# A change to a kernel

A Trainium2 kernel in Tile. Each change is traced through the code before it is run; then its result is given, and at the end why.

## The inputs

From the reference program:

~~~python
D_MODEL = 2048
BATCH = 1
SEQ = 256
DEPTH = 1
CTX_LEN = 256
GRID_W = 64
SSD_EXPAND = 2
D_SSD = SSD_EXPAND * D_MODEL
SSD_HEADDIM = 64
SSD_HEADS = D_SSD // SSD_HEADDIM
SSD_GROUPS = 8
SSD_STATE = 128
SSD_CONV = 5
SSD_CHUNK = 128
GN = SSD_GROUPS * SSD_STATE
D_SC = D_MODEL
SC_CONV = 3
PEER_HEADS = 8
PEER_NKEYS = 128
PEER_EXPERTS = PEER_NKEYS * PEER_NKEYS
PEER_TOPK = 16
PEER_DKEY = 256
PEER_DHALF = PEER_DKEY // 2
PEER_BLOCK = 128
N_ADA = 6
EPS = 1e-6
N_XBC = D_SSD + 2 * GN
OFF_DT = N_XBC
OFF_Z = OFF_DT + 2 * SSD_HEADS
OFF_SC = OFF_Z + D_SSD
OFF_GATE = OFF_SC + 3 * D_SC
N_IN = OFF_GATE + 2 * D_MODEL
kernel_name = "hybrid_ssd_shortconv_peer_dit_block"
_drawn_inputs = setup_inputs
def setup_inputs(seed: int = 0) -> dict:
    key = jax.random.key(seed)
    ks = jax.random.split(key, 24)
    def nrm(k, shape, s):
        return jax.random.normal(k, shape, jnp.float32) * s
    dt0 = jnp.exp(jax.random.uniform(ks[10], (DEPTH, 2, SSD_HEADS), jnp.float32,
                                     math.log(1e-3), math.log(1e-1)))
    return {
        "x": nrm(ks[0], (BATCH, SEQ, D_MODEL), 1.0),
        "c": nrm(ks[1], (BATCH, D_MODEL), 1.0),
        "ctx": nrm(ks[2], (BATCH, CTX_LEN, D_MODEL), 1.0),
        "c_ctx": nrm(ks[3], (D_MODEL,), 1.0),
        "w_ada": nrm(ks[4], (DEPTH, D_MODEL, N_ADA * D_MODEL), D_MODEL ** -0.5),
        "b_ada": nrm(ks[5], (DEPTH, N_ADA * D_MODEL), 0.02),
        "norm1_g": 1.0 + nrm(ks[6], (DEPTH, D_MODEL), 0.02),
        "norm2_g": 1.0 + nrm(ks[7], (DEPTH, D_MODEL), 0.02),
        "w_in": nrm(ks[8], (DEPTH, D_MODEL, N_IN), D_MODEL ** -0.5),
        "ssd_conv_w": nrm(ks[9], (DEPTH, SSD_CONV, N_XBC), SSD_CONV ** -0.5),
        "ssd_conv_b": nrm(ks[11], (DEPTH, N_XBC), 0.02),
        "ssd_dt_bias": dt0 + jnp.log(-jnp.expm1(-dt0)),
        "ssd_A_log": jnp.log(jax.random.uniform(ks[12], (DEPTH, 2, SSD_HEADS), jnp.float32, 1.0, 16.0)),
        "ssd_D": 1.0 + nrm(ks[13], (DEPTH, SSD_HEADS), 0.02),
        "ssd_norm_g": 1.0 + nrm(ks[14], (DEPTH, D_SSD), 0.02),
        "ssd_w_out": nrm(ks[15], (DEPTH, D_SSD, D_MODEL), D_SSD ** -0.5),
        "sc_conv_w": nrm(ks[16], (DEPTH, SC_CONV, D_SC), SC_CONV ** -0.5),
        "sc_w_out": nrm(ks[17], (DEPTH, D_SC, D_MODEL), D_SC ** -0.5),
        "w_o": nrm(ks[18], (DEPTH, D_MODEL, D_MODEL), D_MODEL ** -0.5),
        "peer_w_q": nrm(ks[19], (DEPTH, D_MODEL, PEER_HEADS * PEER_DKEY), D_MODEL ** -0.5),
        "peer_keys": nrm(ks[20], (DEPTH, PEER_HEADS, 2, PEER_NKEYS, PEER_DHALF), PEER_DHALF ** -0.5),
        "peer_u": nrm(ks[21], (DEPTH, PEER_EXPERTS, D_MODEL), D_MODEL ** -0.5),
        "peer_v": nrm(ks[22], (DEPTH, PEER_EXPERTS, D_MODEL), PEER_HEADS ** -0.5),
        "final_g": 1.0 + nrm(ks[23], (D_MODEL,), 0.02),
    }
def setup_inputs(seed=0):
    import zlib
    import numpy as np
    out = dict(_drawn_inputs(seed))
    spreads = {}
    factors = {'ctx': 15.551,
     'norm2_g': 3.73,
     'ssd_conv_b': 6.087,
     'ssd_D': 23.569,
     'ssd_norm_g': 5.535,
     'final_g': 24.971,
     'c_ctx': 2.676}
    for name, (base, spread) in spreads.items():
        noise = np.random.default_rng([zlib.crc32(name.encode()), seed]).standard_normal(out[name].shape)
        drawn = base * np.exp(spread * noise) if base else spread * noise
        out[name] = __import__('jax').numpy.asarray(drawn.astype(out[name].dtype))
    for name, factor in factors.items():
        out[name] = (out[name] * factor).astype(out[name].dtype)
    return out
~~~

## The kernel

This version passes the check below. Parts that the changes do not touch are left out, as marked.

~~~python
from collections import deque
from contextlib import ExitStack
import concourse.bass as bass
import concourse.tile as tile
from concourse import mybir
from concourse._compat import with_exitstack
F32 = mybir.dt.float32
# ... lines 8 to 13 stand in the diff
DRAM = bass.MemoryType.DRAM
PSUM = bass.MemoryType.PSUM
D = 2048
NT = 16
L = 256
# ... lines 19 to 24 stand in the diff
@with_exitstack
def block_kernel(ctx: ExitStack, tc: tile.TileContext, a, out):
    nc = tc.nc
    V, S, P = nc.vector, nc.scalar, nc.tensor
    ctx.enter_context(tc.manual_schedule())
    def pool(name, side=None, space=None):
        kw = dict(name=name, bufs=1, reuse_waits="tile")
        if space is not None:
            return tc.alloc_tile_pool(name=name, bufs=1, space=space)
        if side:
            kw["side"] = side
        return tc.alloc_tile_pool(**kw)
    consts = pool("consts")
    upool = pool("units")
    psum = pool("psum", space=PSUM)
    dram = pool("dram", space=DRAM)
    live = [consts, upool, psum, dram]
    def bank(tag, bufs):
        return psum.tile([128, 512], F32, name=tag, bufs=bufs)
    par = consts.tile([128, NPAR], F32, name="par")
    nc.sync.dma_start(par, a["par"])
    pc, o = {}, 0
    for name, n in _PAR:
        pc[name] = par[:, o:o + n]
        o += n
    dbc = consts.tile([128, 64], F32, name="dbc")
    nc.sync.dma_start(dbc, a["dvec"].to_broadcast([128, 64]))
    jp = consts.tile([128, 128], I32, name="jp")
    nc.gpsimd.iota(jp, pattern=[[1, 128]], base=0, channel_multiplier=-1)
    ident = consts.tile([128, 128], F32, name="ident")
    V.tensor_scalar(ident, jp, 0.0, None, op0=OP.is_equal)
    maskf = consts.tile([128, 128], F32, name="maskf")
    V.tensor_scalar(maskf, jp, 0.0, None, op0=OP.is_ge)
    maskb = consts.tile([128, 128], F32, name="maskb")
    V.tensor_scalar(maskb, jp, 0.0, None, op0=OP.is_le)
# ... lines 60 to 74 left out
    sides = [deque(), deque()]
    credit = [0.0, 0.0]
    def later(k, f):
        due.setdefault(step[0] + k, []).append(f)
    def quarter(w=1.0):
        step[0] += 1
        for f in due.pop(step[0], []):
            f()
        for i, q in enumerate(sides):
            credit[i] += w
            while q and credit[i] > 0:
                try:
                    credit[i] -= next(q[0]) or 1
                except StopIteration:
                    q.popleft()
            if not q:
                credit[i] = min(credit[i], 0.0)
    def drain():
        while due or any(sides):
            quarter(4.0)
    def load(u, hf):
        r = upool.tile([128, 8, 128], F32, name="raw", bufs=6)
        nc.sync.dma_start(r, u["src"][:, 8 * hf:8 * hf + 8, :])
        u["raw"][hf] = r
    def split(u, hf):
        wp, nb = u.get("ring", (upool, 4))
        wh = wp.tile([128, 8, 128], F32R, name="wh", bufs=nb)
        wl = wp.tile([128, 8, 128], F32R, name="wl", bufs=nb)
        S.activation(wh, u["raw"][hf], AF.Copy)
# ... lines 104 to 113 stand in the diff
        ps = u["ps"]() if "ps" in u else bank("pu", 3)
        u["out"] = ps
        w = u["w"]
        seq = [(w[c // 8][0][:, c % 8, :], x(c, n)) for c in range(16) for x in (rh, rl)]
        seq += [(w[c // 8][1][:, c % 8, :], rh(c, n)) for c in range(16)]
        product(seq, ps[:, :n], u.get("first", True), u.get("last", True), n / 256)
    def run(us):
        loads = [(u, hf) for u in us for hf in range(2)]
        splits = deque(x for x in loads if "nosplit" not in x[0])
        used = [False] * len(loads)
        number = {(id(u), hf): n for n, (u, hf) in enumerate(loads)}
        nl = 0
# ... lines 126 to 142 left out
        yield
        for u in us:
            if "nosplit" in u:
# ... lines 146 to 149 left out
                later(3, dots)
# ... lines 151 to 159 left out
    def split_act(h, l, src):
        S.activation(h, src, AF.Copy)
        V.tensor_sub(l, src, h.bitcast(F32))
    def rsqrt_mean(dst, sq, n, wk, count, tag):
        nb = n // 128
        pt = bank(*tag)
        for b in range(nb):
            P.matmul(pt[:, b:b + 1], sq[:, 128 * b:128 * b + 128], ones[:, 0:1], start=True, stop=True)
        r = wk.tile([128, 3, 4], F32, name="rs", bufs=1)
        v, s, q = (r[:, i, 0:nb] for i in range(3))
        V.tensor_scalar(v, pt[:, 0:nb], 1.0 / count, EPS, op0=OP.mult, op1=OP.add)
# ... lines 171 to 174 left out
        V.tensor_scalar(s, s, -0.5, 1.5, op0=OP.mult, op1=OP.add)
        V.tensor_mul(q, q, s)
        pb = bank(*tag)
        for b in range(nb):
            P.matmul(pb[:, 128 * b:128 * b + 128], q[:, b:b + 1].to_broadcast([128, 128]), ident,
                     start=True, stop=True)
        S.activation(dst, pb[:, 0:n], AF.Copy)
    hpool = pool("hpool", side="right")
    live.append(hpool)
    hh = hpool.tile([128, NT, 512], F32R, name="hh")
# ... lines 185 to 187 left out
    S.activation(th, ccol, AF.Tanh, scale=0.5)
    sc32 = st.tile([128, 32], F32, name="sc32")
    V.scalar_tensor_tensor(sc32, th, 1.0, ccol, op0=OP.add, op1=OP.mult)
# ... lines 191 to 195 left out
    for i, src in enumerate((schh[:, 0:16], scll[:, 0:16], schh[:, 16:32], scll[:, 16:32])):
        V.tensor_copy(s4[:, :, 32 * i:32 * i + 32],
                      src.bitcast(F32)[:, :, None].to_broadcast([128, 16, 32]))
    rstd = st.tile([128, 512], F32, name="rstd")
    am = st.tile([128, 2, 16, 2], F32, name="am")
    xk, hlt, kw, kb = {}, {}, {}, []
    ada = [dict(src=a["wada0"][j, hf], raw=[None, None], w=[None, None]) for j in range(NT) for hf in range(2)]
    for n, u in enumerate(ada):
# ... lines 204 to 207 left out
    def x_load(c):
        xk[c] = hpool.tile([128, 512], F32, name="xh", bufs=17)
        nc.sync.dma_start(xk[c], a["xc"][c])
# ... lines 211 to 219 left out
    def ada_mm(j):
        ps = bank("st", 1)
        for hf in range(2):
            u = ada[2 * j + hf]
            for c in range(8):
                wh, wl = (w.rearrange("p (a b) n -> p a (b n)", b=2)[:, c % 4, :] for w in u["w"][c // 4])
                lhs = s4[:, 8 * hf + c, :]
                P.matmul(ps[:, 0:256], lhs, wh, start=hf == 0 and c == 0, stop=False)
                P.matmul(ps[:, 0:256], lhs, wl, start=False, stop=hf == 1 and c == 7)
        row = st.tile([128, 256], F32, name="row", bufs=2)
        S.activation(row, ps[:, 0:256], AF.Copy)
        return row
    def ada_cols(j, row):
        pt = bank("tr", 1)
        for s in range(2):
            P.matmul(pt[:, 2 * s:2 * s + 2], row[:, 128 * s:128 * s + 128], sel, start=True, stop=True)
        for s in range(2):
            b = pc["bada"][:, 16 * s + j:16 * s + j + 1]
            V.tensor_scalar(am[:, s, j, :], pt[:, 2 * s:2 * s + 2], b, None, op0=OP.add)
        V.tensor_scalar(am[:, 1, j, :], am[:, 1, j, :], 1.0, pc["n1g"][:, j:j + 1], op0=OP.add, op1=OP.mult)
    def x_norm(j):
        V.tensor_mul(xk[j], xk[j], rstd)
    def mod(j):
        x = xk[j]
        for w in range(2):
            t = x[:, 256 * w:256 * w + 256]
            S.activation(t, t, AF.Identity, scale=am[:, 1, j, w:w + 1], bias=am[:, 0, j, w:w + 1])
        hlt[j] = hpool.tile([128, 512], F32R, name="xh", bufs=17)
        split_act(hh[:, j, :], hlt[j], x)
    def k_mm(j):
        h, l = kw[j // 2]
        for i in range(NKO):
            o = kb[i]
            P.matmul(o, h[:, j % 2, i, :], hh[:, j, :], start=j == 0, stop=False)
            P.matmul(o, h[:, j % 2, i, :], hlt[j], start=False, stop=False)
            P.matmul(o, l[:, j % 2, i, :], hh[:, j, :], start=False, stop=j == NT - 1)
    def startup(main):
# ... lines 257 to 262 left out
        for c in range(NT):
            sq = st.tile([128, 512], F32, name="sq", bufs=2)
            S.activation(sqs if c == 0 else sq, xk[c], AF.Square)
            if c:
                V.tensor_add(sqs, sqs, sq)
        rsqrt_mean(rstd, sqs, 512, st, D, ("tr", 1))
        kb.extend([bank("pu", 3) for _ in range(3)] + [bank("y", 2) for _ in range(NKO - 3)])
        for j in range(NT + 3):
# ... lines 271 to 278 left out
            if j == NT - 1:
                next(main)
# ... lines 281 to 291 left out
    def h_rhs():
        return (lambda c, n: hh[:, c, 0:n]), (lambda c, n: hlt[c][:, 0:n])
    def win(t, n, epi, **kw):
        return dict(src=a["win"][t], n=n, epi=epi, rhs=h_rhs, **kw)
    tk = {}
    rows_d = dram.tile([128, 2, L], F32, name="rows_d")
    dec_d = dram.tile([128], F32, name="dec_d")
    yz_d = dram.tile([32, 128, L], F32, name="yz_d")
    def dt_work(ps):
        g = gw[0]
        t = {k: g.tile([128, 512], F32, name="wx", bufs=3) for k in ("u", "e", "d")}
        t["q"] = g.tile([128, 512], F32, name="t")
        da = g.tile([128, 2, 512], F32, name="h0")
        we = g.tile([128, 2, 512], F32, name="h1")
# ... lines 306 to 327 stand in the diff
        acc = t["acc"]
        f, b = slice(0, 64), slice(64, 128)
        for lo, hi in ((0, 128), (128, 256), (256, 512)):
            V.tensor_tensor_scan(acc[f, lo:hi], ones[f, 0:hi - lo], t["q"][f, lo:hi], 0.0,
                                 op0=OP.mult, op1=OP.add)
# ... lines 333 to 339 stand in the diff
        V.tensor_copy(tot[f, 1:2], acc[f, 127:128])
        V.tensor_copy(tot[b, 1:2], acc[b, 128:129])
        wc = we[:, 0]
        S.activation(wc[:, 0:256], acc[:, 256:512], AF.Exp, scale=-1.0, bias=tot[:, 0:1])
        S.activation(wc[f, 256:384], acc[f, 0:128], AF.Exp, scale=-1.0, bias=tot[f, 1:2])
        S.activation(wc[b, 256:384], acc[b, 128:256], AF.Exp, scale=-1.0, bias=tot[b, 1:2])
        V.tensor_mul(wc[:, 0:256], wc[:, 0:256], t["dt"][:, 256:512])
        V.tensor_mul(wc[f, 256:384], wc[f, 256:384], t["dt"][f, 0:128])
        V.tensor_mul(wc[b, 256:384], wc[b, 256:384], t["dt"][b, 128:256])
        dec = small[:, 3:4]
        S.activation(dec, tot[:, 1:2], AF.Exp)
        nc.gpsimd.dma_start(dec_d.rearrange("(p o) -> p o", o=1), dec)
        ea = we[:, 1, 0:L]
# ... lines 353 to 359 stand in the diff
        yield 4
        for srcs, o in (((acc[:, 0:128], acc[:, 128:256], t["dt"][:, 0:128], t["dt"][:, 128:256]), 0),
                        ((wc[:, 0:128], wc[:, 128:256], wc[:, 256:384]), 4)):
            pt = bank("tr", 1)
            for i, s in enumerate(srcs):
# ... lines 365 to 371 stand in the diff
        S.activation(dst[:, :n], ps[:, :n], AF.Identity, scale=convw[:, t, 2:3], bias=convb[:, t:t + 1])
        dv = dst[:, :n].rearrange("p (s l) -> p s l", l=L)
        pv = ps[:, :n].rearrange("p (s l) -> p s l", l=L)
        for k in (0, 1, 3, 4):
            d = k - 2
            lo, hi = max(0, -d), min(L, L - d)
            V.scalar_tensor_tensor(dv[:, :, lo:hi], pv[:, :, lo + d:hi + d], convw[:, t, k:k + 1],
                                   dv[:, :, lo:hi], op0=OP.mult, op1=OP.add)
        def silu():
# ... lines 381 to 387 stand in the diff
            s, w = G[g], gw[0]
            if k == 0:
                s["xl"] = w.tile([128, 2, 512], F32, name="xl", bufs=2)
                s["xk"] = w.tile([128, 2, 512], F32, name="xk", bufs=1)
            x = w.tile([128, 512], F32, name="cacc", bufs=2)
            conv(u["out"], 4 * g + k, 512, x)
            def tr():
                pt = bank("tr", 1)
                for i in range(4):
                    P.transpose(pt[:, 128 * i:128 * i + 128], x[:, 128 * i:128 * i + 128], ident)
# ... lines 398 to 404 stand in the diff
            s, w = G[g], gw[0]
            s["b"] = w.tile([128, 512], F32, name="bc")
            conv(u["out"], 32 + g, 512, s["b"])
            def tr():
                pt = bank("tr", 1)
                for i in range(4):
# ... lines 411 to 433 stand in the diff
        s, w = G[g], gw[0]
        tok = tk["tok"]
# ... lines 436 to 456 stand in the diff
                     s["c"][:, 128 * c:128 * c + 128], start=True, stop=True)
        cb = w.tile([128, 2, 2, 128], F32, name="cb")
        for d, m in enumerate((maskf, maskb)):
            V.tensor_mul(cb[:, d], pcb[:, 0:256].rearrange("p (c i) -> p c i", c=2),
                         m[:, None, :].to_broadcast([128, 2, 128]))
        yield
        h0 = w.tile([128, 2, 512], F32, name="h0")
        h1 = w.tile([128, 2, 512], F32, name="h1")
        def wx(d, src, t):
            o = w.tile([128, 512], F32, name="wx", bufs=3)
            V.tensor_mul(x8(o), x8(src), tok[:, t, col(d)][:, :, None].to_broadcast([128, 8, 64]))
            return o
        def seg(q):
            lt = w.tile([128, 2, L], F32, name="lt", bufs=2)
            h = 8 * g + q
            for d in range(2):
                for c in range(2):
                    S.activation(lt[:, d, 128 * c:128 * c + 128], rb[q][:, d, 128 * c:128 * c + 128], AF.Relu,
                                 scale=-1.0, bias=tok[:, c, 64 * d + h:64 * d + h + 1])
            S.activation(lt, lt, AF.Exp, scale=-1.0)
            return lt
        wt = {}
        def weight(q, lt):
            h = 8 * g + q
            for d in range(2):
                for c in range(2):
                    V.scalar_tensor_tensor(lt[:, d, 128 * c:128 * c + 128], lt[:, d, 128 * c:128 * c + 128],
                                           tok[:, 2 + c, 64 * d + h:64 * d + h + 1], cb[:, d, c, :],
                                           op0=OP.mult, op1=OP.mult)
            o = w.tile([128, L], F32, name="wt", bufs=3)
            V.tensor_add(o, lt[:, 0, :], lt[:, 1, :])
            V.scalar_tensor_tensor(o.rearrange("p (c i) -> p c i", c=2),
                                   ident[:, None, :].to_broadcast([128, 2, 128]), dbc[:, h:h + 1],
                                   o.rearrange("p (c i) -> p c i", c=2), op0=OP.mult, op1=OP.add)
            wt[q] = o
        yp = {}
        def intra(q):
# ... lines 494 to 496 left out
            for c in range(2):
                P.matmul(yp[p][64 * i:64 * i + 64, 128 * c:128 * c + 128],
                         s["xl"][:, c, 64 * q:64 * q + 64], wt[q][:, 128 * c:128 * c + 128],
                         start=True, stop=True)
        def inter(p):
            pi = bank("in", 1)
            cs = slice(128 * p, 128 * p + 128)
            for d in range(2):
                for c in range(2):
                    hs = h0 if c == d else h1
                    P.matmul(pi[:, 256 * d + 128 * c:256 * d + 128 * c + 128], hs[:, d, cs],
                             s["c"][:, 128 * c:128 * c + 128], start=True, stop=True)
            t = w.tile([128, 2, L], F32, name="t", bufs=1)
            V.tensor_mul(t, pi.rearrange("p (d l) -> p d l", d=2), eb[p])
# ... lines 511 to 521 stand in the diff
            ps = bank("st", 1)
# ... lines 523 to 529 stand in the diff
                o0 = wx(1, s["xk"][:, 0], 4)
                o1 = wx(1, s["xk"][:, 1], 5)
            V.tensor_mul(x8(h1[:, d]), x8(h0[:, d]), tk["dec"][:, col(d)][:, :, None].to_broadcast([128, 8, 64]))
            V.tensor_add(h1[:, d], h1[:, d], ps2)
            lt[d] = seg(d)
            yield 3
        for q in range(10):
# ... lines 537 to 544 stand in the diff
                yield 1
                if q >= 8:
                    yield 4
# ... lines 548 to 555 stand in the diff
            for i in range(2):
                r = u["raw"][i].rearrange("p a b -> p (a b)")
                V.scalar_tensor_tensor(r, r, 1.0, srow[0][:, 1024 * i:1024 * i + 1024], op0=OP.mult, op1=OP.mult,
                                       accum_out=moda[:, t, i:i + 1])
        return dict(src=a["wada1"][t].rearrange("p (a b) -> p a b", b=128), mm=mm, nosplit=True)
    srow = [None]
    nada = iter(range(64))
    groups = []
    for g in range(NG):
# ... lines 565 to 574 stand in the diff
        sp = pool("srowp", side="right")
# ... lines 576 to 590 stand in the diff
        C["pl"] = p = pool("mid")
        C["gate"] = p.tile([128, NT, L], F32, name="gate")
        C["ysc"] = p.tile([128, NT, L], F32, name="ysc")
    def scc_epi(u):
        C["cs"] = gw[0].tile([128, 512], F32, name="tanh", bufs=1)[:, 0:256]
# ... lines 596 to 603 stand in the diff
            V.scalar_tensor_tensor(ov[:, :, 1:], tv[:, :, :63], scw[:, j, 0:1], ov[:, :, 1:],
                                   op0=OP.mult, op1=OP.add)
            V.scalar_tensor_tensor(ov[:, :, :63], tv[:, :, 1:], scw[:, j, 2:3], ov[:, :, :63],
                                   op0=OP.mult, op1=OP.add)
        return f
    def scb_epi(j):
        def f(u):
            o = C["acc"]
            V.tensor_mul(o, o, u["out"][:, 0:256])
            split_act(hh[:, j, 256:512], hlt[j][:, 256:512], o)
        return f
    def half_rhs(k):
        def f():
            o = slice(256 * k, 256 * k + 256)
            return (lambda c, n: hh[:, c, o]), (lambda c, n: hlt[c][:, o])
        return f
    def scout_epi(j):
        def f(u):
            S.activation(C["ysc"][:, j, :], u["out"][:, 0:256], AF.Copy)
        return f
    def gsc_epi(j):
        def f(u):
            t = C["pl"].tile([128, L], F32, name="mt", bufs=2)
            S.activation(t, u["out"][:, 0:256], AF.Tanh, scale=0.5)
            y = C["ysc"][:, j, :]
            V.scalar_tensor_tensor(y, t, 1.0, y, op0=OP.add, op1=OP.mult)
        return f
    def gssd_epi(j):
        def f(u):
            S.activation(C["gate"][:, j, :], u["out"][:, 0:256], AF.Tanh, scale=0.5)
        return f
    def fill(h):
        for k in range(8):
            t = C["pl"].tile([128, 2, L], F32, name="ygt", bufs=3)
            nc.gpsimd.dma_start(t, yz_d[16 * h + 2 * k:16 * h + 2 * k + 2].rearrange("k p l -> p k l"))
            yield 0.7 if h else 2
            for i in range(2):
                c = 2 * k + i
                gcol = pc["normg"][:, 16 * h + c:16 * h + c + 1]
                o = slice(256 - 256 * h, 512 - 256 * h)
                S.activation(hh[:, c, o], t[:, i], AF.Copy, scale=gcol)
                sq = C["pl"].tile([128, L], F32, name="sq2", bufs=2)
# ... lines 646 to 650 left out
                V.scalar_tensor_tensor(hlt[c][:, o], t[:, i], gcol, hh[:, c, o].bitcast(F32),
                                       op0=OP.mult, op1=OP.subtract)
            yield 0.7 if h else 2
    mid = []
    for j in range(NT):
        mid += [win(97 + j, 256, scc_epi), win(113 + j, 256, scx_epi(j)), win(81 + j, 256, scb_epi(j))]
    mid += [dict(src=a["scout"][j], n=256, rhs=half_rhs(1), epi=scout_epi(j)) for j in range(NT)]
    mid[48]["before"] = start_c
    mid += [win(145 + j, 256, gsc_epi(j)) for j in range(NT)]
    mid += [win(129 + j, 256, gssd_epi(j)) for j in range(NT)]
    mid[64]["before"] = lambda: sides[0].append(fill(0))
    def act_rhs(h, l):
        def f():
            return (lambda c, n: C[h][:, c, 0:n]), (lambda c, n: C[l][:, c, 0:n])
        return f
    def start_out():
        drain()
        def rest():
            yield from fill(1)
            later(2, total)
        def total():
            rsqrt_mean(rsd, sqacc, 256, C["pl"], 4096, ("st", 1))
        sides[0].append(rest())
        C["sp"].release()
        C["pm"] = q = pool("merged")
        C["mh"] = q.tile([128, NT, L], F32R, name="mh")
        C["ml"] = q.tile([128, NT, L], F32R, name="ml")
    def wout_epi(j):
        def f(u):
            t = C["pl"].tile([128, L], F32, name="mt", bufs=2)
            V.tensor_mul(t, u["out"][:, 0:256], rsd)
            V.scalar_tensor_tensor(t, C["gate"][:, j, :], 1.0, t, op0=OP.add, op1=OP.mult)
            V.tensor_add(t, t, C["ysc"][:, j, :])
            split_act(C["mh"][:, j, :], C["ml"][:, j, :], t)
# ... lines 685 to 692 left out
    for js in [range(0, 3)] + [range(j, min(j + 2, NT)) for j in range(3, NT, 2)]:
        for hf in range(2):
            for k in js:
                mid += [dict(src=a["wout"][k, hf], n=256, rhs=half_rhs(1 - hf), ps=wout_ps(k, hf),
# ... lines 697 to 700 left out
    x1 = [None]
    def start_wo():
        drain()
        hpool.release()
        live.append(pool("x1p", side="right"))
        x1[0] = live[-1].tile([128, NT, L], F32, name="x1")
        nc.gpsimd.dma_start(x1[0], a["xc"][:, :, 0:256].rearrange("c p l -> p c l"))
# ... lines 708 to 710 left out
        V.tensor_scalar(mods[:, 64:80], mods[:, 64:80], 1.0, None, op0=OP.add)
        V.tensor_mul(mods[:, 64:80], mods[:, 64:80], pc["n2g"])
    def square(j, first):
        sq = C["sqp"].tile([128, L], F32, name="sq2", bufs=2)
        S.activation(sq, x1[0][:, j, :], AF.Square)
# ... lines 716 to 719 left out
    def wo_epi(j):
        def f(u):
            x = x1[0][:, j, :]
            V.scalar_tensor_tensor(x, u["out"][:, 0:256], mods[:, 32 + j:33 + j], x, op0=OP.mult, op1=OP.add)
            C["sqp"] = C["pl"]
            square(j, j == 0)
        return f
    wo = [dict(src=a["wo"][j], n=256, rhs=act_rhs("mh", "ml"), epi=wo_epi(j)) for j in range(NT)]
    wo[0]["before"] = start_wo
    stream = []
    for n, u in enumerate(mid):
        stream.append(u)
        if n < 96 and n % 2 == 0:
            t = next(nada, None)
            if t is not None:
                stream.append(ada2(t))
# ... lines 736 to 738 left out
    E = {}
    def start_peer():
        drain()
        C["pm"].release()
        C["pl"].release()
        E["pa"] = pool("actp")
        E["p1"] = p = pool("route")
        E["ph"] = q = pool("h2p", side="right")
        C["h2h"] = q.tile([128, NT, L], F32R, name="h2h")
        C["h2l"] = q.tile([128, NT, L], F32R, name="h2l")
        E["q"] = p.tile([128, 16, L], F32, name="qT")
        E["keys"] = p.tile([128, 16, 128], F32, name="keys")
        nc.sync.dma_start(E["keys"], a["keys"])
        io = p.tile([128, 128], I32, name="io")
        nc.gpsimd.iota(io, pattern=[[1, 128]], base=0, channel_multiplier=0)
        E["iota"] = E["pa"].tile([128, 128], F32, name="iota")
        V.tensor_copy(E["iota"], io)
        E["tokT"] = E["pa"].tile([128, 3, L], F32, name="tokT")
        rsqrt_mean(rsd, sqacc, 256, p, D, ("st", 1))
        for j in range(NT):
            t = p.tile([128, L], F32, name="h2t", bufs=3)
            V.tensor_mul(t, x1[0][:, j, :], rsd)
            S.activation(t, t, AF.Identity, scale=mods[:, 64 + j:65 + j], bias=mods[:, 48 + j:49 + j])
            split_act(C["h2h"][:, j, :], C["h2l"][:, j, :], t)
    def q_epi(k):
        def f(u):
            S.activation(E["q"][:, k, :], u["out"][:, 0:256], AF.Copy)
            if k == 15:
                later(3, lambda: sides[0].append(route()))
        return f
    wq = [dict(src=a["wq"][k], n=256, rhs=act_rhs("h2h", "h2l"), epi=q_epi(k)) for k in range(16)]
    wq[0]["before"] = start_peer
    def pair_mm(u):
        h, l = C["h2h"], C["h2l"]
        ps = [bank("pu", 3) for _ in range(2)]
        for c in range(16):
            for o, v in zip(ps, wq[:2]):
                wh, wl = (w[:, c % 8, :] for w in v["w"][c // 8])
                P.matmul(o[:, 0:256], wh, h[:, c, :], start=c == 0, stop=False)
                P.matmul(o[:, 0:256], wh, l[:, c, :], start=False, stop=False)
                P.matmul(o[:, 0:256], wl, h[:, c, :], start=False, stop=c == 15)
# ... lines 780 to 788 left out
    def route():
        p = E["p1"]
        iota = E["iota"]
        for b in range(2):
            sc = p.tile([128, 16, 128], F32, name="sc", bufs=1)
            for q in range(4):
                ps = bank("st", 1)
                for i in range(4):
                    P.matmul(ps[:, 128 * i:128 * i + 128], E["q"][:, 4 * q + i, 128 * b:128 * b + 128],
                             E["keys"][:, 4 * q + i, :], start=True, stop=True)
                S.activation(sc[:, 4 * q:4 * q + 4, :].rearrange("p a n -> p (a n)"), ps, AF.Copy)
                yield
            sv = p.tile([128, 8, 2, 16], F32, name="sv", bufs=2)
            si = p.tile([128, 16, 16], U32, name="si", bufs=2)
            for k in range(16):
                tmp = p.tile([128, 256], F32, name="ttmp", bufs=2)
                top16(sv[:, k // 2, k % 2, :], si[:, k, :], sc[:, k, :], tmp[:, 0:128])
                yield 2.5
# ... lines 807 to 809 left out
            V.tensor_tensor(cand, sv[:, :, 0, :, None].to_broadcast([128, 8, 16, 16]),
                            sv[:, :, 1, None, :].to_broadcast([128, 8, 16, 16]), op=OP.add)
            yield 4
            ts = p.tile([128, 8, 16], F32, name="ts", bufs=2)
            ti = p.tile([128, 8, 16], U32, name="ti", bufs=2)
            for h in range(8):
                tmp = p.tile([128, 256], F32, name="ttmp", bufs=2)
                top16(ts[:, h, :], ti[:, h, :], cand[:, h].rearrange("p a c -> p (a c)"), tmp)
                yield 4
# ... lines 819 to 825 left out
            for s in range(2):
                eq = p.tile([128, 8, 16, 16], F32, name="eq")
                V.tensor_tensor(eq.rearrange("p h k c -> p (h k) c"),
                                iota[:, None, 0:16].to_broadcast([128, 128, 16]),
                                abf[:, s, :, None].to_broadcast([128, 128, 16]), op=OP.is_equal)
                yield 4
                V.tensor_mul(eq, eq, sf[:, :, s, None, :].to_broadcast([128, 8, 16, 16]))
                yield 4
                V.tensor_reduce(gx[:, s], eq.rearrange("p h k c -> p (h k) c"), axis=AX.X, op=OP.add)
                yield 4
            gv = gx[:, 2].rearrange("p (h k) -> p h k", k=16)
            V.tensor_sub(gv, ts, ts[:, :, 0:1].to_broadcast([128, 8, 16]))
            S.activation(gx[:, 2], gx[:, 2], AF.Exp)
            sm = p.tile([128, 8], F32, name="sm", bufs=2)
            V.tensor_reduce(sm, gv, axis=AX.X, op=OP.add)
            V.reciprocal(sm, sm)
            V.tensor_mul(gv, gv, sm[:, :, None].to_broadcast([128, 8, 16]))
            yield 4
            pt = bank("tr", 1)
            for i in range(3):
                P.transpose(pt[:, 128 * i:128 * i + 128], gx[:, i], ident)
            S.activation(E["tokT"][:, :, 128 * b:128 * b + 128],
                         pt[:, 0:384].rearrange("p (i t) -> p i t", i=3), AF.Copy)
# ... lines 849 to 881 stand in the diff
        def f(u):
            if k % 8 == 0:
                E["ast"] = E["pa"].tile([128, 8, L], F32, name="ast", bufs=2)
            S.activation(E["ast"][:, k % 8, :], u["out"][:, 0:256], AF.Gelu)
            if k % 8 == 7:
                nc.gpsimd.dma_start(act_d[k // 8], E["ast"])
        return f
    pu = [dict(src=a["pu"][k], n=256, rhs=act_rhs("h2h", "h2l"), epi=u_epi(k)) for k in range(128)]
    def start_v():
        drain()
        E["pv"] = pool("vp")
        sides[0].append(prep(0))
    pu[114]["before"] = start_v
    def prep(g):
        p = E["pv"]
# ... lines 897 to 902 left out
        E["w", g] = (h, l)
        yield 2.5
        yield 2.5
        yield 2.5
        for q in range(4):
            s = slice(2 * q, 2 * q + 2)
            av = act[:, s, :].rearrange("p n (b t) -> p n b t", t=16)
            V.tensor_mul(av, av, gg[:, :, s, :].rearrange("p b n t -> p n b t"))
            yield 2.5
            split_act(h[:, s, :], l[:, s, :], act[:, s, :])
            yield 2.5
    def v_mm(g):
        def mm(u):
            h, l = E["w", g]
# ... lines 917 to 923 left out
    def v_epi(g, k):
        def f(u):
            for hf in range(2):
                j = 2 * k + hf
                x = x1[0][:, j, :]
                V.scalar_tensor_tensor(x, u["out"][:, 256 * hf:256 * hf + 256], mods[:, 80 + j:81 + j], x,
                                       op0=OP.mult, op1=OP.add)
                if g == 15:
                    C["sqp"] = E["pv"]
                    square(j, j == 0)
                    S.activation(x, x, AF.Copy, scale=pc["fg"][:, j:j + 1])
        return f
    def v_start(g):
        def f():
            drain()
            if g == 0:
                E["ph"].release()
            if g < 15:
                sides[0].append(prep(g + 1))
        return f
    pv = []
    for g in range(16):
        vs = [dict(src=a["pv"][g, k], mm=v_mm(g), epi=v_epi(g, k)) for k in range(8)]
        vs[0]["before"] = v_start(g)
        pv += vs
    stream = groups + stream + wq + pu + pv
# ... lines 950 to 955 left out
    rsqrt_mean(rsd, sqacc, 256, E["pv"], D, ("st", 1))
    for j in range(0, NT, 4):
        x = x1[0][:, j:j + 4, :]
        V.tensor_mul(x, x, rsd[:, None, :].to_broadcast([128, 4, L]))
        (nc.sync, nc.scalar)[j // 4 % 2].dma_start(out[:, j:j + 4, :], x)
    E["pv"].release()
    E["pa"].release()
# ... lines 963 to 965 left out
def layout(i):
# ... lines 967 to 975 left out
    d["xc"] = np.ascontiguousarray(np.concatenate(
        [i[k][0].T.reshape(16, 128, 256) for k in ("x", "ctx")], axis=2))
# ... lines 978 to 981 left out
    d["win"] = kunits(i["w_in"][0])[:, 0]
    tiles = [48, 0, 1, 2, 3][:NKO]
    d["wfirst"] = np.ascontiguousarray(d["win"][tiles].reshape(NKO, 128, 8, 2, 128).transpose(2, 1, 3, 0, 4))
# ... lines 985 to 1008 left out
def kernel(**inputs):
# ... lines 1010 to 1019 left out
    with _tile.TileContext(nc) as tc:
        block_kernel(tc, a, out)
# ... lines 1022 to 1024 left out
~~~

## The check

Each version is built for the chip and then run in the instruction-level simulator with its race detector on. The run must end, and the outputs must be finite and agree with the reference within bounds. A version can fail by a data race, a semaphore race, a deadlock, NaN or inf, wrong values, a read of memory that it has not written, or a refusal by the build. The simulator fills memory that was never written with NaN and refuses most reads of bytes that still belong to an earlier tile. Tile gives a tile its slot at its first write; tiles of one tag take their slots in the order in which the code first writes them, while other ready work may be reordered; a deadlock over slots is found when the kernel is built. The race detector takes semaphore waits and drains, with what follows from them, as order. Queue order serves between TensorE's matmuls and transposes, except in the row-tile case below; on another engine it does not order a compute instruction's write after an earlier compute instruction's read, whatever the distance. It also counts as data races, when nothing orders them, two engines on one PSUM bank and 32-partition quadrant, reads included; two matmuls from different row tiles of one tiling mode into one bank and quadrant; and two Pool instructions in which different Q7 cores both read or both write the same 16 partitions, the cores being counted from each operand's start partition. A wait on an engine's compute instruction covers its earlier compute instructions. Most reads of SBUF or PSUM bytes last written under another tensor's name are refused, padding included.

## Change 1, to the kernel above

~~~diff
--- before.py
+++ after.py
@@ -8,6 +8,7 @@
 F32R = mybir.dt.float32r
 I32 = mybir.dt.int32
 U32 = mybir.dt.uint32
+F16 = mybir.dt.float16
 AF = mybir.ActivationFunctionType
 OP = mybir.AluOpType
 AX = mybir.AxisListType
@@ -19,6 +20,8 @@
 NG = 8
 EPS = 1e-6
 NKO = 5
+SLAG, LAG = 3, 10
+DTP = 3
 _PAR = [("convw", 240), ("convb", 48), ("dtb", 1), ("alog", 1), ("normg", 32), ("scw", 48),
         ("n1g", 16), ("n2g", 16), ("fg", 16), ("bada", 96), ("ccol", 32)]
 NPAR = sum(n for _, n in _PAR)
@@ -104,10 +107,11 @@
         V.tensor_sub(wl, u["raw"][hf], wh.bitcast(F32))
         u["w"][hf] = (wh, wl)
     def product(seq, ps, first, last, w):
+        n = int(12 / w)
         for i, (x, y) in enumerate(seq):
             P.matmul(ps, x, y, start=first and i == 0, stop=last and i == len(seq) - 1)
-            if i % 12 == 11:
-                quarter(w)
+            if i % n == n - 1:
+                quarter(1 if w == 1 else 4 / 3 if i >= 2 * n else 0)
     def std_mm(u):
         rh, rl = u["rhs"]()
         n = u["n"]
@@ -306,22 +310,23 @@
         t["dt"], t["acc"] = da[:, 0], da[:, 1]
         small = g.tile([128, 4], F32, name="dts")
         S.activation(t["u"], ps, AF.Identity, bias=pc["dtb"])
+        yield DTP
         S.activation(t["e"], t["u"], AF.Abs)
         S.activation(t["e"], t["e"], AF.Exp, scale=-1.0)
         V.tensor_scalar(t["d"], t["e"], 2.0, None, op0=OP.add)
         V.reciprocal(t["q"], t["d"])
-        yield 2
+        yield DTP
         V.tensor_mul(t["e"], t["e"], t["q"])
         V.tensor_mul(t["d"], t["e"], t["e"])
         V.tensor_scalar(t["q"], t["d"], 1.0 / 17, None, op0=OP.mult)
         for k in (15, 13, 11, 9, 7, 5, 3):
             if k % 4 == 3:
-                yield 2
+                yield DTP
             V.scalar_tensor_tensor(t["q"], t["q"], 1.0 / k, t["d"], op0=OP.add, op1=OP.mult)
         V.scalar_tensor_tensor(t["q"], t["q"], 1.0, t["e"], op0=OP.add, op1=OP.mult)
         V.tensor_scalar(t["u"], t["u"], 0.0, None, op0=OP.max)
         V.scalar_tensor_tensor(t["dt"], t["q"], 2.0, t["u"], op0=OP.mult, op1=OP.add)
-        yield 2
+        yield DTP
         av = small[:, 0:1]
         S.activation(av, pc["alog"], AF.Exp)
         V.tensor_scalar(t["q"], t["dt"], av, -1.0, op0=OP.mult, op1=OP.mult)
@@ -333,7 +338,7 @@
             rv = slice(hi - 1, lo - 1 if lo else None, -1)
             V.tensor_tensor_scan(acc[b, rv], ones[b, 0:hi - lo], t["q"][b, rv], 0.0,
                                  op0=OP.mult, op1=OP.add)
-        yield 2
+        yield DTP
         tot = small[:, 1:3]
         V.tensor_copy(tot[f, 0:1], acc[f, 511:512])
         V.tensor_copy(tot[b, 0:1], acc[b, 256:257])
@@ -353,7 +358,7 @@
         S.activation(ea, acc[:, 0:256], AF.Exp)
         nc.gpsimd.dma_start(rows_d[:, 0, :], acc[:, 0:256])
         nc.gpsimd.dma_start(rows_d[:, 1, :], ea)
-        yield 2
+        yield DTP
         tk["tok"] = g.tile([128, 7, 128], F32, name="tok")
         tk["dec"] = g.tile([128, 128], F32, name="decb")
         nc.gpsimd.dma_start(tk["dec"], dec_d[None, :].to_broadcast([128, 128]))
@@ -365,7 +370,7 @@
                 P.transpose(pt[:, 128 * i:128 * i + 128], s, ident)
             n = len(srcs)
             S.activation(tk["tok"][:, o:o + n, :].rearrange("p a b -> p (a b)"), pt[:, 0:128 * n], AF.Copy)
-            yield 2
+            yield DTP
     gw = [None]
     C = {}
     def conv(ps, t, n, dst):
@@ -381,7 +386,7 @@
             tn = gw[0].tile([128, 512], F32, name="tanh", bufs=1)
             S.activation(tn[:, :n], dst[:, :n], AF.Tanh)
             V.scalar_tensor_tensor(dst[:, :n], tn[:, :n], 1.0, dst[:, :n], op0=OP.add, op1=OP.mult)
-        later(1, silu)
+        later(SLAG, silu)
     G = [dict() for _ in range(NG)]
     def xs_epi(g, k):
         def f(u):
@@ -398,7 +403,7 @@
                 pv = pt.rearrange("p (t c) -> p t c", c=128)
                 S.activation(s["xl"][:, :, 128 * k:128 * k + 128], pv[:, 0:2], AF.Copy)
                 S.activation(s["xk"][:, :, 128 * k:128 * k + 128], pv[:, 2:4], AF.Copy)
-            later(6, tr)
+            later(LAG, tr)
         return f
     def b_epi(g):
         def f(u):
@@ -411,23 +416,22 @@
                     P.transpose(pt[:, 128 * i:128 * i + 128], s["b"][:, 128 * i:128 * i + 128], ident)
                 s["bt"] = w.tile([128, 4, 128], F32, name="bt")
                 S.activation(s["bt"].rearrange("p a b -> p (a b)"), pt, AF.Copy)
-            later(6, tr)
+            later(LAG, tr)
         return f
     def c_epi(g):
         def f(u):
             s, w = G[g], gw[0]
             s["c"] = w.tile([128, 256], F32, name="cc")
             conv(u["out"], 40 + g, 256, s["c"])
-            later(3 if g else 7, lambda: sides[0 if g else 1].append(ssd(g)))
+            later(6 if g else 7, lambda: sides[0 if g else 1].append(ssd(g)))
         return f
     def z_epi(g, k):
         def f(u):
             s, w = G[g], gw[0]
-            if k == 0:
-                s["z"] = w.tile([128, 4, 256], F32, name="z")
-            tn = w.tile([128, 512], F32, name="tanh", bufs=1)
-            S.activation(tn[:, :256], u["out"][:, :256], AF.Tanh, scale=0.5)
-            V.scalar_tensor_tensor(s["z"][:, k, :], tn[:, :256], 1.0, u["out"][:, :256],
+            tn = w.tile([128, L], F32, name="tz", bufs=1)
+            S.activation(tn, u["out"][:, :256], AF.Tanh, scale=0.5)
+            s["z", k] = w.tile([128, L], F32, name="z", bufs=6)
+            V.scalar_tensor_tensor(s["z", k], tn, 1.0, u["out"][:, :256],
                                    op0=OP.add, op1=OP.mult)
         return f
     def ssd(g):
@@ -436,21 +440,21 @@
         x8 = lambda t: t.rearrange("p (h d) -> p h d", d=64)
         col = lambda d: slice(64 * d + 8 * g, 64 * d + 8 * g + 8)
         def rows(q):
-            b = w.tile([128, 2, L], F32, name="rb", bufs=2)
+            b = w.tile([128, 2, L], F32, name="rb", bufs=3)
             h = 8 * g + q
             nc.gpsimd.dma_start(b, bass.AP(tensor=rows_d.tensor, offset=rows_d.offset + h * 512,
                                            ap=[[0, 128], [64 * 512, 2], [1, L]]))
             return b
         def erows(p):
-            b = w.tile([128, 2, L], F32, name="eb", bufs=2)
+            b = w.tile([128, 2, L], F32, name="eb", bufs=1)
             for i in range(2):
                 h = 8 * g + 2 * p + i
                 nc.gpsimd.dma_start(b[64 * i:64 * i + 64],
                                     bass.AP(tensor=rows_d.tensor, offset=rows_d.offset + h * 512 + L,
                                             ap=[[0, 64], [64 * 512, 2], [1, L]]))
             return b
-        rb = {q: rows(q) for q in range(2)}
-        eb = {p: erows(p) for p in range(2)}
+        rb = {q: rows(q) for q in range(3)}
+        eb = {0: erows(0)}
         pcb = bank("st", 1)
         for c in range(2):
             P.matmul(pcb[:, 128 * c:128 * c + 128], s["b"][:, 128 * c:128 * c + 128],
@@ -511,11 +515,11 @@
             V.tensor_add(t[:, 0], t[:, 0], t[:, 1])
             V.tensor_add(t[:, 0], t[:, 0], yp[p][:, 0:256])
             yz = w.tile([128, L], F32, name="yz", bufs=2)
-            V.scalar_tensor_tensor(yz, t[:, 0], 0.5, s["z"][:, p, :], op0=OP.mult, op1=OP.mult)
+            V.scalar_tensor_tensor(yz, t[:, 0], 0.5, s["z", p], op0=OP.mult, op1=OP.mult)
             nc.gpsimd.dma_start(yz_d[4 * g + p], yz)
         o0 = wx(0, s["xk"][:, 0], 4)
         o1 = wx(0, s["xk"][:, 1], 5)
-        yield 2
+        yield 3
         lt = {}
         for d in range(2):
             o2 = wx(d, s["xl"][:, d], 6)
@@ -523,7 +527,7 @@
             P.matmul(ps, s["bt"][:, 2, :], o0, start=True, stop=False)
             P.matmul(ps, s["bt"][:, 3, :], o1, start=False, stop=True)
             S.activation(h0[:, d], ps, AF.Copy)
-            yield 2
+            yield 3
             ps2 = bank("in", 1)
             P.matmul(ps2, s["bt"][:, d, :], o2, start=True, stop=True)
             if d == 0:
@@ -537,8 +541,9 @@
             if q < 8:
                 weight(q, lt.pop(q))
                 yield 2
+            if q + 3 < 8:
+                rb[q + 3] = rows(q + 3)
             if q + 2 < 8:
-                rb[q + 2] = rows(q + 2)
                 lt[q + 2] = seg(q + 2)
             if q >= 2:
                 intra(q - 2)
@@ -548,8 +553,8 @@
                 if q % 2:
                     p = q // 2 - 1
                     inter(p)
-                    if p + 2 < 4:
-                        eb[p + 2] = erows(p + 2)
+                    if p + 1 < 4:
+                        eb[p + 1] = erows(p + 1)
                     yield 1.5
     def ada2(t):
         def mm(u):
@@ -565,10 +570,16 @@
         xs = [win(4 * g + k, 512, xs_epi(g, k)) for k in range(4)]
         if g == 0:
             xs = xs[NKO - 1:]
-        for n, u in enumerate(xs + [win(32 + g, 512, b_epi(g))]):
-            groups += [u] + ([ada2(next(nada))] if n in (0, 2) and g or (g, n) in ((1, 4), (2, 4)) else [])
-        groups += [win(40 + g, 256, c_epi(g))]
-        groups += [win(49 + 4 * g + k, 256, z_epi(g, k)) for k in range(4)]
+        zs = [win(49 + 4 * g + k, 256, z_epi(g, k)) for k in range(4)]
+        bc = [win(32 + g, 512, b_epi(g)), win(40 + g, 256, c_epi(g))]
+        if g == 0:
+            groups += zs + xs + bc
+        else:
+            for n in range(4):
+                groups += [xs[n]] + zs[n:n + (g < 7 or n < 3)] + ([ada2(next(nada))] if n in (0, 2) or n == 3 and g < 3 else [])
+            groups += bc
+            if g == 7:
+                groups += zs[3:]
     def start_groups():
         st.release()
         gw[0] = pool("gw")
@@ -576,15 +587,19 @@
         C["sp"] = sp
         srow[0] = r = sp.tile([128, D], F32, name="srow")
         nc.sync.dma_start(r, a["crow"].to_broadcast([128, D]))
-        for i in range(4):
+        def silu_c(i):
             t, q = gw[0].tile([128, 512], F32, name="wx", bufs=3), r[:, 512 * i:512 * i + 512]
             S.activation(t, q, AF.Tanh, scale=0.5)
             V.scalar_tensor_tensor(q, t, 1.0, q, op0=OP.add, op1=OP.mult)
             V.tensor_scalar_mul(q, q, 0.5)
-        sides[1].append(dt_work(kb[0]))
+        for i in range(4):
+            later(18 + 3 * i, lambda i=i: silu_c(i))
+        work = dt_work(kb[0])
+        next(work)
+        sides[1].append(work)
         xs_epi(0, 0)(dict(out=kb[1]))
         for k in range(1, NKO - 1):
-            later(3 * k - 2, lambda k=k: xs_epi(0, k)(dict(out=kb[1 + k])))
+            later((0, 3, 9, 12)[k], lambda k=k: xs_epi(0, k)(dict(out=kb[1 + k])))
     def start_c():
         drain()
         gw[0].release()
@@ -596,8 +611,9 @@
         S.activation(C["cs"], u["out"][:, 0:256], AF.Copy)
     def scx_epi(j):
         def f(u):
-            t = gw[0].tile([128, 2, 512], F32, name="xk", bufs=1)[:, 0, 0:256]
-            C["acc"] = o = gw[0].tile([128, 512], F32, name="cacc", bufs=2)[:, 0:256]
+            b = gw[0].tile([128, 512], F32, name="cacc", bufs=2)
+            t, o = b[:, 0:256], b[:, 256:512]
+            C["acc"] = o
             V.tensor_mul(t, u["out"][:, 0:256], C["cs"])
             V.tensor_scalar(o, t, scw[:, j, 1:2], None, op0=OP.mult)
             tv, ov = (x.rearrange("p (r l) -> p r l", l=64) for x in (t, o))
@@ -849,33 +865,43 @@
             yield
         p.release()
         E["p2"] = p = pool("scatter")
-        nt, gt = E["tokT"], E["tokT"][:, 2]
+        t16 = p.tile([128, 4, L], F16, name="t16")
+        gs = p.tile([128, L], F32, name="gs")
+        V.tensor_copy(t16[:, 0:2], E["tokT"][:, 0:2])
+        V.tensor_scalar_mul(gs, E["tokT"][:, 2], 32768.0)
+        V.tensor_copy(t16[:, 2], gs)
+        V.tensor_sub(t16[:, 3], gs, t16[:, 2])
+        it = p.tile([128, 128, 16], F16, name="it16")
+        V.tensor_copy(it, iota[:, :, None].to_broadcast([128, 128, 16]))
+        yield 2
         oh = {}
         def onehot(tb):
-            c = slice(16 * tb, 16 * tb + 16)
-            ob = p.tile([128, 16, 128], F32, name="ohb", bufs=2)
-            oa = p.tile([128, 16, 128], F32, name="oha", bufs=2)
-            it = iota[:, None, :].to_broadcast([128, 16, 128])
-            V.tensor_tensor(ob, it, nt[:, 1, c][:, :, None].to_broadcast([128, 16, 128]), op=OP.is_equal)
-            yield 4
-            V.tensor_tensor(oa, it, nt[:, 0, c][:, :, None].to_broadcast([128, 16, 128]), op=OP.is_equal)
-            yield 4
-            V.tensor_mul(oa, oa, gt[:, c][:, :, None].to_broadcast([128, 16, 128]))
-            yield 4
-            oh[tb] = (ob, oa)
+            ob, oa, ol = (p.tile([128, 128, 16], F16, name=n, bufs=2) for n in ("ohb", "oha", "ohl"))
+            tok = lambda i: t16[:, i, None, 16 * tb:16 * tb + 16].to_broadcast([128, 128, 16])
+            V.tensor_tensor(ob, it, tok(1), op=OP.is_equal)
+            yield 2
+            V.tensor_tensor(ol, it, tok(0), op=OP.is_equal)
+            yield 2
+            V.tensor_mul(oa, ol, tok(2))
+            yield 2
+            V.tensor_mul(ol, ol, tok(3))
+            oh[tb] = (ob, oa, ol)
         yield from onehot(0)
+        yield 6
         for tb in range(16):
             gst = p.tile([128, 128, 16], F32, name="gst", bufs=2)
             nxt = onehot(tb + 1) if tb < 15 else iter(())
-            ob, oa = oh.pop(tb)
+            ob, oa, ol = oh.pop(tb)
             for q in range(4):
                 pt = bank(*(("tr", 1), ("y", 2), ("in", 1), ("y", 2))[q])
                 for i in range(4):
-                    P.matmul(pt[:, 128 * i:128 * i + 128], ob[:, 4 * q + i, :], oa[:, 4 * q + i, :],
-                             start=True, stop=True)
-                S.activation(gst[:, :, 4 * q:4 * q + 4], pt.rearrange("p (t n) -> p n t", n=128), AF.Copy)
+                    o, t = pt[:, 128 * i:128 * i + 128], 4 * q + i
+                    P.matmul(o, ob[:, :, t], oa[:, :, t], start=True, stop=False)
+                    P.matmul(o, ob[:, :, t], ol[:, :, t], start=False, stop=True)
+                S.activation(gst[:, :, 4 * q:4 * q + 4], pt.rearrange("p (t n) -> p n t", n=128), AF.Copy,
+                             scale=1.0 / 32768)
                 next(nxt, None)
-                yield 4
+                yield 3
             nc.gpsimd.dma_start(g_d[tb], gst)
         p.release()
     def u_epi(k):
~~~

### Trace

1. Hunks, in order.
 - `F16` is added, with `SLAG, LAG = 3, 10` and `DTP = 3`.
 - `product` takes 6-matmul steps for n=512, with credit 0, 0, then 4/3.
 - `dt_work` yields 3, with one extra yield after its read of `ps`.
 - `silu` and `tr` delays grow. `ssd(g)` starts 6 steps after `c_epi` (7 for g=0).
 - `z` becomes six [128,256] slots and `tz` is new. `rb` goes 2→3 and `eb` 2→1.
 - Two or three `ssd` yields grow, and row prefetch becomes q+3.
 - The group order interleaves z with xs. `silu_c` is deferred, and the startup convs run at 3, 9, 12.
 - `scx_epi` shares one `cacc` tile. The scatter goes to fp16 with a hi/lo gate.

2. `product`. For n=512, w=2.0 and n=6. 48 matmuls give 8 steps, i=5 and 11 with credit 0, the other six 4/3, so 8 in all. For n=256 there are 4 steps of 1. `start`/`stop` are unaltered. The credit per unit equals the old 4×2 and 4×1.

3. Startup PSUM. `kb[0..2]` hold the three `pu` banks. z0 needs `kb[0]`: `next(work)` emits `S.activation(t["u"], ps, ...)` at once. z1 needs `kb[1]`, read by `xs_epi(0, 0)` immediately. z2 starts after step 8 and needs `kb[2]`, read by the k=1 conv at step 3. `kb[3]` and `kb[4]` are `y` banks, read at 9 and 12, long before `ssd(0)`. The banks close.

4. Startup `cacc`, bufs=2. k=0 is written at 0 and transposed at 10; k=1 at 3 and 13. k=2 is written at step 9, before the transpose at 10 is emitted. Is that a cycle? ScalarE stalls on k=2. The step-10 PE transposes read x(0), silu'd at step 3, and sit behind 24 matmuls of z2. `seq` is built from `w[c // 8]`, so both halves' splits were emitted before the z2 product began. PE therefore arrives without ScalarE. k=3 at 12 against `tr` at 13 lies within z3's unit (steps 13 to 16 follow step 12), so step 13 needs z3's splits. Their emission place is left out; a lookahead split, which four `wh` slots allow, precedes it.

5. `wx`, bufs=3. With one credit per z step, `dt_work` pieces run at 1, 4, 7, 10, 13, 16. The step-16 piece does the last printed reads of `u`, `e`, `d`. `silu_c` first takes `wx` at 18, after these. It rewrites `srow` in place, and `ada2` reads it only from group 1. Closed.

6. `dt_work` before `ssd(0)`. Its remaining cost is 18+3+3+4+6 = 34, and group 0 supplies 16+8+8+4 = 36. Both share `sides[1]`, so the order holds regardless. `tok` exists first.

7. `ssd` cost: 1+3+12 = 16, q=0,1: 4, then 3, 4.5, 3, 4.5, 3, 4.5, 5, 6.5, total 54. `ssd(0)` on `sides[1]` starts at step 7 of the next xs unit. By `c_epi(1)`+6 it has received about 54.7+4, so it ends before `ssd(1)` starts on the other side. The shared tags do not interleave.

8. `z`, six slots. z(g+1,2) needs z(g,0), read by `inter(0)` once 26 credits are spent. From step 6 of xs0 the credit is 4, z0 8, xs1 16, z1 20, xs2 28, z2 32. Since 32 > 26 it is emitted. z(g+1,3) at 44 needs `inter(1)` at 33.5. Closed.

9. `xk`, bufs=1. The d=1 sources are read after 7 credits. The next `tr` write comes ten steps after xs0's epilogue, at about 12 credits. Closed. `b`: its `tr` at +10 falls on the same step as `ssd`'s append (4+6), but was appended to that `due` list first, so `bt` precedes. `silu` of c at +3 precedes +6.

10. `cc`, bufs=1. `inter(3)` needs more than 52.5 credits. An ordinary group has 56 by `c_epi(g+1)`. Group 7 moves z3 after c, leaving 52, so `conv` writes `cc` before `inter(3)` of `ssd(6)` is emitted. Does this lock? `inter(3)` is emitted at the first step of z3 (53). ScalarE waits for it; PE needs z3's first 12 matmuls, whose splits must precede the epilogue. The lines placing splits and epilogues are left out. With splits a unit ahead, PE reaches `inter(3)`; its `in` bank was freed by `inter(2)`'s VectorE read, emitted earlier. No cycle is shown, though this is the thinnest margin.

11. `rb`: `rows(q + 3)` reuses the slot of rb[q], whose `seg(q)` is already emitted. `eb` bufs=1: `erows(p + 1)` follows `inter(p)`, its last reader. The `yz` DMA precedes it on the Pool queue and waits for data only from VectorE. `lt`: `seg(q + 2)` follows `weight(q)`. All in order.

12. `scx_epi`: t and o are disjoint halves of one `cacc`. `C["acc"]` lives to `scb_epi`, and the next allocation takes the other slot. Old xs tiles were transposed 10 steps after xs3(7), inside b and c (12 steps). `tanh` for `cs` comes after c's silu. Closed.

13. Scatter. Indices below 128 are exact in fp16. Gates ≤ 1 times 32768 fit below fp16's maximum; hi plus lo leaves about 2^-22 relative error, and `scale=1.0 / 32768` undoes it. All outputs are SBUF; both matmul operands are fp16, output fp32. Each 128-column region does start then accumulate back to back, so a later `start` clears the bits of finished columns only. `onehot` has three yields, and the fourth `next` runs the lo multiply and sets `oh`. `ohl` is read by `oa` before its in-place overwrite, both on VectorE with Tile's dependency. Every byte is written before reading.

14. Space. Scatter: 2+1+4+24+16 = 47 KiB against 48. `gw`: about +3 KiB (z +2, tz +1, rb +2, eb −2); the total cannot be formed from printed lines.

15. Weighing. No fault is certain. The riskiest access is `cc` of group 7, then `cacc` at startup. Each closes on `seq` needing both halves of `u["w"]` before a product, plus an unprinted lookahead. The forecast is a pass, with deadlock as the main alternative.

Verdict before the run: it passes the check (chance of passing: 77 in 100).

### Result

The version passed the check.

## Why change 1 passed

A near version deadlocked:

~~~text
DeadlockException: Deadlock detected!
Tile rb_2674 (needed by I-2675, InstDMACopy from kernel.py::450) is waiting for a slot of tag 'rb' (without tag= or offset=, a tile's tag is its name) of pool 'gw' (bufs=3); all of that tag's slots are held by rb_2417, rb_2419, rb_2421.
Tile xk_2280 (needed by I-2416, InstActivation from kernel.py::410) is waiting for a slot of tag 'xk' (without tag= or offset=, a tile's tag is its name) of pool 'gw' (bufs=1); all of that tag's slots are held by xk_1688.
[cut]
~~~

From that version to this one (the hunks that bear on the fault; 8 others are left out):

~~~diff
--- before.py
+++ after.py
@@ -21,5 +21,5 @@
 EPS = 1e-6
 NKO = 5
-SLAG, LAG = 3, 8
+SLAG, LAG = 3, 10
 DTP = 3
 _PAR = [("convw", 240), ("convb", 48), ("dtb", 1), ("alog", 1), ("normg", 32), ("scw", 48),
@@ -596,14 +588,14 @@
         srow[0] = r = sp.tile([128, D], F32, name="srow")
         nc.sync.dma_start(r, a["crow"].to_broadcast([128, D]))
-        def silu_c():
-            for i in range(4):
-                t, q = gw[0].tile([128, 512], F32, name="wx", bufs=3), r[:, 512 * i:512 * i + 512]
-                S.activation(t, q, AF.Tanh, scale=0.5)
-                V.scalar_tensor_tensor(q, t, 1.0, q, op0=OP.add, op1=OP.mult)
-                V.tensor_scalar_mul(q, q, 0.5)
-                yield 2
+        def silu_c(i):
+            t, q = gw[0].tile([128, 512], F32, name="wx", bufs=3), r[:, 512 * i:512 * i + 512]
+            S.activation(t, q, AF.Tanh, scale=0.5)
+            V.scalar_tensor_tensor(q, t, 1.0, q, op0=OP.add, op1=OP.mult)
+            V.tensor_scalar_mul(q, q, 0.5)
+        for i in range(4):
+            later(18 + 3 * i, lambda i=i: silu_c(i))
         work = dt_work(kb[0])
         next(work)
-        sides[1] += [work, silu_c()]
+        sides[1].append(work)
         xs_epi(0, 0)(dict(out=kb[1]))
         for k in range(1, NKO - 1):
~~~

The tight place is `xk`, `bufs=1`, between groups 0 and 1. It is safe when `tr` of `xs_epi(1, 0)` is emitted after `ssd(0)` has emitted its last `xk` reads.

With `NKO = 5`, `xs[NKO - 1:]` is empty, so group 0 gives 16+8+4 = 28 credits by its c epilogue, T (epilogues taken at unit end). `dt_work` has 34 left. `ssd(0)` starts at T+7 (28+6.67 > 34) and emits the `wx(1, s["xk"]...)` reads at T+15. `LAG = 10` puts `tr` at T+18.

In the near version, `silu_c` sat between them in `sides[1]`, adding 8: 42 credits, first exceeded at T+16 (28+8+4+2.67). `tr` with lag 8 also falls on T+16, and `quarter` runs `due` first. The ids agree: `I-2416` writes `xk_2280`, then `rb_2417`, `rb_2419`, `rb_2421` appear.

Likely, ScalarE then holds `I-2416` for `xk_1688`, whose last reads are VectorE's and come behind the `conv` of xs1, which needs its `S.activation` behind `I-2416`. `seg` cannot free `rb`.

Moving `silu_c` to `later(18 + 3 * i, ...)` restores the order. By this count that alone leaves one step at lag 8 (not run), and `LAG = 10` adds two. The rule is the message's: a slot waits for its holders.

On a chip. No chip run of this version is shown, and a pass in the simulator leaves that open.

The trace in hindsight. The forecast was right. Step 9 decided it, but left `ssd(0)`, the tightest case, uncounted. Step 6 is false: "group 0 supplies 16+8+8+4 = 36"; `xs[NKO - 1:]` is empty, so it supplies 28, less than the 34 that `dt_work` needs. Step 7 inherits this: "it has received about 54.7+4"; `ssd(0)` gets 54 by `c_epi(1)`, and 5.33 more by +6. Steps 4 and 10 rested on left-out lines about when splits are emitted; the pass settles that neither the startup `cacc` nor the `cc` of group 7 deadlocks, and that the space in step 14 suffices.

To carry over. When side work is queued on a credit schedule around a one-slot tag, count the credits of the irregular first group from its actual unit list. Then check that the next group's first write is emitted after the last read of the old tile, or, where it is emitted before, that the reading engine reaches that read without the stalled engine.
